# A change to a kernel

A Trainium2 kernel in Tile. Each change is traced through the code before it is run; then its result is given, and at the end why.

## The inputs

From the reference program:

~~~python
D_MODEL = 2048
BATCH = 1
SEQ = 256
DEPTH = 1
N_MEM = 256
D_MIX = 2 * D_MODEL
D_SSD = D_MIX // 2
D_SC = D_MIX - D_SSD
SSD_HEADDIM = 64
SSD_HEADS = D_SSD // SSD_HEADDIM
SSD_GROUPS = 4
SSD_STATE = 128
SSD_CONV = 4
SSD_CHUNK = 256
D_XBC = D_SSD + 2 * SSD_GROUPS * SSD_STATE
DT_MIN = 1e-3
DT_MAX = 1e-1
SC_CONV = 3
SC_GROUPS = 16
XA_HEADS = 4
XA_HEADDIM = 128
D_XA = XA_HEADS * XA_HEADDIM
D_FF = ((8 * D_MODEL + 3 * 256 - 1) // (3 * 256)) * 256
NORM_EPS = 1e-5
D_IN_PROJ = D_SSD + D_XBC + SSD_HEADS + 3 * D_SC
IN_SPLITS = [D_SSD,
             D_SSD + D_XBC,
             D_SSD + D_XBC + SSD_HEADS,
             D_SSD + D_XBC + SSD_HEADS + D_SC,
             D_SSD + D_XBC + SSD_HEADS + 2 * D_SC]
CHUNK = 64
Q_BLOCK = 128
HEAD_DIM = 64
N_HEADS_DIFF = D_MODEL // (4 * HEAD_DIM)
N_HEADS_SB = D_MODEL // (4 * HEAD_DIM)
N_HEADS_CH = D_MODEL // (4 * HEAD_DIM)
DIFF_WIDTH = N_HEADS_DIFF * 2 * HEAD_DIM
SB_WIDTH = N_HEADS_SB * HEAD_DIM
def setup_inputs(seed=0):
    out = dict(first_inputs(seed))
    for name, value in second_inputs(seed + 1).items():
        if name != "x":
            out[name + "_2"] = value
    return out
def setup_inputs(seed=0):
    import zlib
    import numpy as np
    out = dict(_drawn_inputs(seed))
    spreads = {}
    factors = {'d_skip': 6.176,
     'ssd_norm': 3.839,
     'sc_norm': 4.28,
     'mem_norm': 8.0,
     'norm_xa': 8.0,
     'norm_ffn': 4.111,
     'lambda_q2_2': 8.0,
     'lambda_k2_2': 7.822,
     'diff_subln_2': 2.747,
     'sb_norm_2': 2.841,
     'ch_norm_2': 2.889,
     'conv_b_2': 7.018,
     'lambda_q1_2': 64.0,
     'lambda_k1_2': 8.0,
     'ffn_norm_2': 3.43}
    for name, (base, spread) in spreads.items():
        noise = np.random.default_rng([zlib.crc32(name.encode()), seed]).standard_normal(out[name].shape)
        drawn = base * np.exp(spread * noise) if base else spread * noise
        out[name] = jnp.asarray(drawn.astype(out[name].dtype))
    for name, factor in factors.items():
        out[name] = (out[name] * factor).astype(out[name].dtype)
    return out
~~~

## The kernel

This version passes the check below.

~~~python
import math
from contextlib import ExitStack
import numpy as np
import concourse.bass as bass
import concourse.tile as tile
from concourse import mybir
from concourse._compat import with_exitstack
F32 = mybir.dt.float32
F32R = mybir.dt.float32r
I32 = mybir.dt.int32
AF = mybir.ActivationFunctionType
ALU = mybir.AluOpType
AX = mybir.AxisListType
P = 128
T = 256
D = 2048
NB = D // P
DFF = 5632
NFB = DFF // P
NXBC = 3072 // P
HEADS = 32
EPS = 1e-5
EPS2 = 1e-6
MASKED = -1e30
_PCOLS = [
    ("norm_mix", 16), ("norm_xa", 16), ("norm_ffn", 16), ("norm_final", 16), ("mem_norm", 16),
    ("attn_norm_2", 16), ("ffn_norm_2", 16), ("final_norm_2", 16),
    ("ssd_conv_w", 4 * NXBC), ("ssd_conv_b", NXBC), ("ssd_norm", 16), ("sc_norm", 16),
    ("sc_conv_w", 3 * 16), ("conv_w_2", 3 * NFB), ("conv_b_2", NFB),
    ("diff_subln_2", 1), ("sb_norm_2", 4), ("ch_norm_2", 4),
    ("dt_bias", HEADS), ("a_log", HEADS), ("d_skip", HEADS),
    ("lambda_q1_2", 64), ("lambda_k1_2", 64), ("lambda_q2_2", 64), ("lambda_k2_2", 64),
]
_POFF = {}
_n = 0
for _k, _w in _PCOLS:
    _POFF[_k] = _n
    _n += _w
NPAR = _n
NGAIN = 128
_CCOLS = [("ident", 128), ("triu", 128), ("ones", 128), ("triu2", 128), ("step", 128)]
_LCOLS = [("strict", 384), ("dist", 384)]
_COFF = {}
_n = 0
for _k, _w in _CCOLS:
    _COFF[_k] = _n
    _n += _w
NCST = _n
_WEIGHTS = {
    "w_in": (D, [(0, 2048, 512), (2048, 5120, 256), (5152, 11296, 256)]),
    "w_out": (2 * D, [(0, D, 256)]),
    "w_q": (D, [(0, 512, 256)]), "w_k": (D, [(0, 512, 256)]), "w_v": (D, [(0, 512, 512)]),
    "w_o": (512, [(0, D, 256)]),
    "w_gate": (D, [(0, DFF, 256)]), "w_up": (D, [(0, DFF, 256)]), "w_down": (DFF, [(0, D, 256)]),
    "w_qkv_2": (D, [(0, 2048, 256), (2048, 3072, 512), (3072, 4096, 256), (4096, 4608, 512),
                    (4608, 5632, 256), (5632, 6144, 512)]),
    "w_o_2": (D, [(0, D, 256)]),
    "w_gate_2": (D, [(0, DFF, 256)]), "w_up_2": (D, [(0, DFF, 256)]), "w_down_2": (DFF, [(0, D, 256)]),
}
def _tile_index(name, r0, c0):
    rows, parts = _WEIGHTS[name]
    n = 0
    for a, b, width in parts:
        per = rows * width // (1024 * P)
        if a <= c0 < b:
            return n + (c0 - a) // width * per + r0 * width // (1024 * P)
        n += (b - a) // width * per
    raise ValueError((name, r0, c0))
@with_exitstack
def block_kernel(ctx: ExitStack, tc: tile.TileContext, g: dict, out: bass.AP, dump=None):
    nc = tc.nc
    V, S, PE = nc.vector, nc.scalar, nc.tensor
    cp = ctx.enter_context(tc.tile_pool(name="cp", bufs=1))
    wp = ctx.enter_context(tc.tile_pool(name="wp", bufs=3))
    big = ctx.enter_context(tc.tile_pool(name="big", bufs=1))
    tp = ctx.enter_context(tc.tile_pool(name="tp", bufs=2))
    mmp = ctx.enter_context(tc.tile_pool(name="mmp", bufs=2, space=bass.MemoryType.PSUM))
    sdp = ctx.enter_context(tc.tile_pool(name="sdp", bufs=4, space=bass.MemoryType.PSUM))
    dr = ctx.enter_context(tc.tile_pool(name="dr", bufs=1, space=bass.MemoryType.DRAM))
    def r32(ap):
        return ap.bitcast(F32)
    def over(ap, n):
        return ap.unsqueeze(1).broadcast_to([ap.shape[0], n, ap.shape[1]])
    ident = cp.tile([P, P], F32, name="ident")
    nc.scalar.dma_start(ident, g["consts"][:, 0:P])
    gains = cp.tile([P, NGAIN], F32, name="gains")
    nc.scalar.dma_start(gains, g["params"][:, 0:NGAIN])
    cst = cp.tile([P, NCST - P], F32, name="cst")
    par = cp.tile([P, NPAR - NGAIN], F32, name="par")
    def C(name):
        o = _COFF[name] - P
        return cst[:, o:o + dict(_CCOLS)[name]]
    def pcol(name, j=0, n=1):
        o = _POFF[name] + j
        return gains[:, o:o + n] if o < NGAIN else par[:, o - NGAIN:o - NGAIN + n]
    ones = C("ones")
    triu1 = cst[:, 0:256]
    cbmask = cst[:, 0:384]
    cnt = [0]
    def nm(s):
        cnt[0] += 1
        return f"{s}_{cnt[0]}"
    def x_tile(tag, bufs):
        return big.tile([P, 4, 512], F32R, name=nm(tag), tag=tag, bufs=bufs)
    def q_tile(shape, name="q"):
        return big.tile(shape, F32, name=nm(name), tag="Q", bufs=8)
    def a_tile(dt=F32R):
        return big.tile([P, 4, 512], dt, name=nm("A"), tag="A", bufs=5)
    def v_tile():
        return big.tile([P, 4, 512], F32R, name=nm("V"), tag="V", bufs=3)
    def tmp(w, tag, bufs=2, dt=F32, parts=P):
        shape = [parts] + (list(w) if isinstance(w, (list, tuple)) else [w])
        return tp.tile(shape, dt, name=nm(tag), tag=tag, bufs=bufs)
    def bank(shape, pool=None, tag="sd"):
        return (pool or sdp).tile(shape, F32, name=nm(tag), tag=tag)
    def rsqrt(v, n):
        i = tmp(n, "rq_i", dt=I32)
        V.tensor_scalar(i, v.bitcast(I32), 1, None, ALU.arith_shift_right)
        V.tensor_scalar(i, i, -1.0, float(0x5F3759DF), ALU.mult, ALU.add)
        y = i.bitcast(F32)
        for it in range(3):
            w = tmp(n, "rq_w")
            V.tensor_tensor(w, y, y, ALU.mult)
            V.scalar_tensor_tensor(w, w, -0.5, v, ALU.mult, ALU.mult)
            y2 = tmp(n, "rq_y", bufs=4)
            V.scalar_tensor_tensor(y2, w, 1.5, y, ALU.add, ALU.mult)
            y = y2
        return y
    def mean_eps(ps, n, width, eps):
        v = tmp(n, "rq_v")
        V.tensor_scalar(v, ps, 1.0 / width, eps, ALU.mult, ALU.add)
        return v
    def tok_sums(sq_list, into, col):
        for h in range(2):
            PE.matmul(into[:, h, col:col + 1], sq_list[:, h * P:(h + 1) * P], ones[:, 0:1],
                      start=True, stop=True)
    def spread(r_tok_cols):
        ps = bank([P, 256])
        for h in range(2):
            dg = tmp(P, "diag")
            V.tensor_scalar(dg, ident, r_tok_cols[h], None, ALU.mult)
            PE.matmul(ps[:, h * P:(h + 1) * P], ones, dg, start=True, stop=True)
        return ps
    side = []
    rate = [1]
    def step():
        while side:
            try:
                next(side[0])
                return
            except StopIteration:
                side.pop(0)
    def tick():
        for _ in range(rate[0]):
            step()
    def flush():
        while side:
            step()
    def split_w(raw, shape):
        wh = wp.tile(shape, F32R, name=nm("wh"), tag="wh", bufs=3)
        wl = wp.tile(shape, F32R, name=nm("wl"), tag="wl", bufs=3)
        S.activation(wh, raw, AF.Copy)
        V.tensor_tensor(wl, raw, r32(wh), ALU.subtract)
        return wh, wl
    def load_w(w, r0, c0, nk, cols):
        raw = wp.tile([P, nk, cols], F32, name=nm("raw"), tag="raw", bufs=4)
        nc.sync.dma_start(raw, g[w][_tile_index(w, r0, c0)].rearrange("p (k n) -> p k n", k=nk))
        return split_w(raw, [P, nk, cols])
    def products(ps, wh, wl, xt, first, last):
        for j in range(2):
            for k in range(4):
                PE.matmul(ps[:, j, :], wh[:, k, j * P:(j + 1) * P], xt[:, k, :], start=first and k == 0, stop=False)
        for j in range(2):
            for k in range(4):
                PE.matmul(ps[:, j, 0:256], wl[:, k, j * P:(j + 1) * P], xt[:, k, 0:256],
                          start=False, stop=last and k == 3)
    def project_f(w, r0, c0, xts):
        ps = mmp.tile([P, 2, 512], F32, name=nm("mm"), tag="mm")
        nk = len(xts)
        for kt, xt in enumerate(xts):
            wh, wl = load_w(w, r0 + 512 * kt, c0, 4, 256)
            products(ps, wh, wl, xt, kt == 0, kt == nk - 1)
            tick()
        return ps
    def project_s(w, r0, c0, xt):
        ps = mmp.tile([P, 2, 256], F32, name=nm("mm"), tag="mm")
        wh, wl = load_w(w, r0, c0, 4, 256)
        for part, (a, o) in enumerate(((wh, 0), (wh, 256), (wl, 0))):
            for j in range(2):
                for k in range(4):
                    PE.matmul(ps[:, j, :], a[:, k, j * P:(j + 1) * P], xt[:, k, o:o + 256],
                              start=part == 0 and j == 0 and k == 0, stop=part == 2 and j == 1 and k == 3)
        tick()
        return ps
    def total(ps):
        t = tmp((2, 256), "t2", 5)
        S.activation(t, ps[:, :, 256:512], AF.Copy)
        V.tensor_tensor(t, ps[:, :, 0:256], t, ALU.add)
        return t
    def project_t(w, r0, c0, xts):
        ps = mmp.tile([P, 2, 512], F32, name=nm("mm"), tag="mm")
        nk = 2 * len(xts)
        for kt in range(nk):
            wh, wl = load_w(w, r0 + 256 * kt, c0, 2, 512)
            xt = xts[kt // 2]
            for t in range(2):
                for kk in range(2):
                    k = 2 * (kt % 2) + kk
                    hi = xt[:, k, t * P:(t + 1) * P]
                    lo = xt[:, k, 256 + t * P:256 + (t + 1) * P]
                    PE.matmul(ps[:, t, :], hi, wh[:, kk, :], start=kt == 0 and kk == 0, stop=False)
                    PE.matmul(ps[:, t, :], lo, wh[:, kk, :], start=False, stop=False)
                    PE.matmul(ps[:, t, :], hi, wl[:, kk, :], start=False, stop=kt == nk - 1 and kk == 1)
            tick()
        return [ps[:, 0, :], ps[:, 1, :]]
    def split_scaled(dst, j, src, gcol):
        S.activation(dst[:, j, 0:256], src, AF.Copy, scale=gcol)
        V.scalar_tensor_tensor(dst[:, j, 256:512], src, gcol, r32(dst[:, j, 0:256]), ALU.mult, ALU.subtract)
    def split_plain(dst, j, n, src):
        S.activation(dst[:, j:j + n, 0:256], src, AF.Copy)
        V.tensor_tensor(dst[:, j:j + n, 256:512], src, r32(dst[:, j:j + n, 0:256]), ALU.subtract)
    class Norm:
        def __init__(self, gain=None):
            self.acc = None
            self.gain = gain
        def add(self, blk, src):
            sq = tmp((2, 256), "t2", 5)
            if self.gain is None:
                S.activation(sq, src, AF.Square)
            else:
                for j in range(2):
                    S.activation(sq[:, j, :], src[:, j, :], AF.Square, scale=pcol(self.gain, blk + j))
            if self.acc is None:
                self.acc = tp.tile([P, 256], F32, name=nm("ssq"), tag="ssq", bufs=2)
                V.tensor_tensor(self.acc, sq[:, 0, :], sq[:, 1, :], ALU.add)
            else:
                V.tensor_tensor(self.acc, self.acc, sq[:, 0, :], ALU.add)
                V.tensor_tensor(self.acc, self.acc, sq[:, 1, :], ALU.add)
        def sums(self):
            ps = bank([P, 2, 1])
            tok_sums(self.acc, ps, 0)
            return ps[:, :, 0]
    def keep_tok(y, name):
        t = tp.tile([P, 2], F32, name=nm(name), tag="rtok", bufs=4)
        V.tensor_copy(t, y)
        return t
    def keep_spread(r_tok, mult=None):
        ps = spread([r_tok[:, h:h + 1] for h in range(2)])
        t = tp.tile([P, 256], F32, name=nm("rB"), tag="rB", bufs=2)
        S.activation(t, ps, AF.Copy)
        return t
    def finish_norm(nrm, eps):
        r = keep_tok(rsqrt(mean_eps(nrm.sums(), 2, D, eps), 2), "rtok")
        return r, keep_spread(r)
    def dbg(name, ap):
        if dump is not None and name in dump:
            nc.sync.dma_start(dump[name], ap)
    def flat(t):
        return t.rearrange("p a b -> p (a b)")
    def norm_heads(ops, nh, eps, gains, dst):
        wd_h = 512 // nh
        ss = tmp((2, nh), "hss")
        for t in range(2):
            sq = tmp((2, 256), "t2", 5)
            S.activation(flat(sq), ops[t], AF.Square)
            V.tensor_reduce(ss[:, t, :], flat(sq).rearrange("p (h d) -> p h d", d=wd_h), AX.X, ALU.add)
            yield
        r = rsqrt(mean_eps(flat(ss), 2 * nh, wd_h, eps), 2 * nh)
        yield
        o = q_tile([P, 2, 512], "o")
        for t in range(2):
            V.tensor_tensor(o[:, t, :].rearrange("p (h d) -> p h d", d=wd_h),
                            ops[t].rearrange("p (h d) -> p h d", d=wd_h),
                            r[:, t * nh:(t + 1) * nh].unsqueeze(2).broadcast_to([P, nh, wd_h]), ALU.mult)
        yield
        for b in range(2):
            ps = bank([P, 2, 256])
            for j in range(2):
                for t in range(2):
                    c = (2 * b + j) * P
                    PE.transpose(ps[:, j, t * P:(t + 1) * P], o[:, t, c:c + P], ident)
            for j in range(2):
                split_scaled(dst, 2 * b + j, ps[:, j, :], gains[2 * b + j])
            yield
    xts = []
    nrm = Norm()
    def next_x(n):
        xin = q_tile([P, 4, 256], "xin")
        for b in range(2):
            s_ = slice(2 * b, 2 * b + 2)
            nc.scalar.dma_start(xin[:, s_, :], g["x"][n][:, s_, :])
        xt = x_tile("X", 4)
        for j in range(4):
            split_scaled(xt, j, xin[:, j, :], pcol("norm_mix", 4 * n + j))
        for b in range(2):
            nrm.add(4 * n + 2 * b, xin[:, 2 * b:2 * b + 2, :])
        xts.append(xt)
    def first_groups(c0):
        pss = [mmp.tile([P, 2, 512], F32, name=nm("mm"), tag="mm") for _ in range(2)]
        for kt in range(4):
            next_x(kt)
            if kt == 1:
                nc.scalar.dma_start(cst, g["consts"][:, P:NCST])
                nc.scalar.dma_start(par, g["params"][:, NGAIN:NPAR])
            for i, ps in enumerate(pss):
                wh, wl = load_w("w_in", 512 * kt, c0 + 256 * i, 4, 256)
                products(ps, wh, wl, xts[kt], kt == 0, kt == 3)
        return pss
    xpad = [cp.tile([P, 2, 259], F32, name=f"xpad{i}") for i in range(2)]
    for t in xpad:
        nc.gpsimd.memset(t[:, :, 0:3], 0.0)
    pad_i = [0]
    def next_pad():
        pad_i[0] += 1
        return xpad[pad_i[0] % 2]
    def conv_silu(c0, blk0, dst, pss=None):
        for b in range(2):
            xp = next_pad()
            ps = pss[b] if pss else project_f("w_in", 0, c0 + 256 * b, xts)
            V.tensor_tensor(xp[:, :, 3:259], total(ps), over(rB, 2), ALU.mult)
            acc = tmp((2, 256), "t2", 5)
            for j in range(2):
                blk = blk0 + 2 * b + j
                tap = [pcol("ssd_conv_w", i * NXBC + blk) for i in range(4)]
                S.activation(acc[:, j, :], xp[:, j, 0:256], AF.Identity, scale=tap[0],
                             bias=pcol("ssd_conv_b", blk))
                for i in range(1, 4):
                    V.scalar_tensor_tensor(acc[:, j, :], xp[:, j, i:i + 256], tap[i], acc[:, j, :],
                                           ALU.mult, ALU.add)
            S.activation(dst[:, 2 * b:2 * b + 2, :], acc, AF.Silu)
    dt = cp.tile([P, 2, 32], F32, name="dt")
    acs_t = cp.tile([P, 2, 32], F32, name="acs_t")
    acs_dram = dr.tile([32, 256], F32, name="acs_dram")
    def time_steps():
        wd = wp.tile([P, 16, 32], F32, name="wd", tag="raw", bufs=4)
        nc.scalar.dma_start(wd, g["w_dt"].rearrange("p (k n) -> p k n", k=16))
        wdh, wdl = split_w(wd, [P, 16, 32])
        dps = bank([P, 512])
        for k in range(16):
            if k % 8 == 7:
                yield
            xt = xts[k // 4]
            PE.matmul(dps[0:32, :], wdh[:, k, :], xt[:, k % 4, :], start=k == 0, stop=False)
            PE.matmul(dps[0:32, 0:256], wdl[:, k, :], xt[:, k % 4, 0:256], start=False, stop=k == 15)
        dpt = tmp((2, 256), "t2", 5)
        S.activation(dpt[0:32, 0, :], dps[0:32, 256:512], AF.Copy)
        V.tensor_tensor(dpt[0:32, 0, :], dps[0:32, 0:256], dpt[0:32, 0, :], ALU.add)
        yield
        dps = bank([P, 2, 32])
        for t in range(2):
            PE.transpose(dps[:, t, :], dpt[0:32, 0, t * P:(t + 1) * P], ident[0:32, 0:32])
        dtw = tp.tile([P, 8, 2, 32], F32, name="dtw", tag="t2", bufs=5)
        z = dtw[:, 0, :, :]
        for t in range(2):
            V.scalar_tensor_tensor(z[:, t, :], dps[:, t, :], r_tok[:, t:t + 1], pcol("dt_bias", 0, HEADS),
                                   ALU.mult, ALU.add)
        yield
        e = dtw[:, 1, :, :]
        S.activation(e, z, AF.Abs)
        S.activation(e, e, AF.Exp, scale=-1.0)
        s = dtw[:, 2, :, :]
        V.tensor_scalar(s, e, 2.0, None, ALU.add)
        V.reciprocal(s, s)
        V.tensor_tensor(s, s, e, ALU.mult)
        yield
        s2 = dtw[:, 3, :, :]
        V.tensor_tensor(s2, s, s, ALU.mult)
        q = dtw[:, 4, :, :]
        V.tensor_scalar(q, s2, 1.0 / 17, None, ALU.mult)
        for c in (15, 13, 11, 9, 7, 5, 3):
            V.scalar_tensor_tensor(q, q, 1.0 / c, s2, ALU.add, ALU.mult)
        V.scalar_tensor_tensor(q, q, 1.0, s, ALU.add, ALU.mult)
        V.tensor_scalar(z, z, 0.0, None, ALU.max)
        V.scalar_tensor_tensor(dt, q, 2.0, z, ALU.mult, ALU.add)
        yield
        ea = tmp(32, "dt_ea", 1)
        S.activation(ea, pcol("a_log", 0, HEADS), AF.Exp)
        dA = dtw[:, 5, :, :]
        V.scalar_tensor_tensor(dA, dt, -1.0, over(ea, 2), ALU.mult, ALU.mult)
        yield
        aps = bank([P, 256])
        PE.matmul(aps[0:32, :], dA[:, 0, :], triu1, start=True, stop=False)
        PE.matmul(aps[0:32, 128:256], dA[:, 1, :], triu1[:, 0:128], start=False, stop=True)
        acs = tmp((2, 256), "t2", 5)[:, 0, :]
        V.tensor_copy(acs[0:32, :], aps[0:32, :])
        nc.scalar.dma_start(acs_dram, acs[0:32, :])
        tps = bank([P, 2, 32])
        PE.matmul(tps[:, 0, :], triu1[:, 0:128], dA[:, 0, :], start=True, stop=True)
        PE.matmul(tps[:, 1, :], ones, dA[:, 0, :], start=True, stop=False)
        PE.matmul(tps[:, 1, :], triu1[:, 0:128], dA[:, 1, :], start=False, stop=True)
        V.tensor_copy(acs_t, tps)
    pss = first_groups(4096)
    r_tok, rB = finish_norm(nrm, EPS)
    side.append(time_steps())
    BC = []
    for i in range(2):
        t = q_tile([P, 4, 256], "BC")
        conv_silu(4096 + 512 * i, 16 + 4 * i, t, None if i else pss)
        BC.append(t)
    Bt, Ct = BC
    zx = []
    for gi in range(4):
        zt = a_tile(F32)
        banks = project_t("w_in", 0, 512 * gi, xts)
        for t in range(2):
            S.activation(zt[:, t, :], banks[t], AF.Silu, scale=r_tok[:, t:t + 1])
        xs = zt.rearrange("p a b -> p (a b)")[:, 1024:2048].rearrange("p (a b) -> p a b", a=4)
        conv_silu(2048 + 512 * gi, 4 * gi, xs)
        zx.append((zt, xs))
    def ssd_group(gi):
        zt, xs = zx[gi]
        cps = bank([P, 384])
        PE.matmul(cps[:, 0:256], Bt[:, gi, 0:128], Ct[:, gi, :], start=True, stop=True)
        PE.matmul(cps[:, 256:384], Bt[:, gi, 128:256], Ct[:, gi, 128:256], start=True, stop=True)
        cb = tmp(384, "w384", 3)
        V.tensor_tensor(cb, cps, cbmask, ALU.mult)
        yield
        xdt = q_tile([P, 2, 512], "xdt")
        xsd = q_tile([P, 2, 512], "xsd")
        for t in range(2):
            ps = bank([P, 512])
            for j in range(4):
                PE.transpose(ps[:, j * P:(j + 1) * P], xs[:, j, t * P:(t + 1) * P], ident)
            p8 = ps.rearrange("p (h d) -> p h d", d=64)
            V.tensor_tensor(xdt[:, t, :].rearrange("p (h d) -> p h d", d=64), p8,
                            dt[:, t, 8 * gi:8 * gi + 8].unsqueeze(2).broadcast_to([P, 8, 64]), ALU.mult)
            V.tensor_tensor(xsd[:, t, :].rearrange("p (h d) -> p h d", d=64), p8,
                            pcol("d_skip", 8 * gi, 8).unsqueeze(2).broadcast_to([P, 8, 64]), ALU.mult)
            yield
        yps = [bank([P, 512]) for _ in range(2)]
        for pr in range(4):
            h0 = 8 * gi + 2 * pr
            row = tmp((2, 256), "t2", 5)
            nc.scalar.dma_start(row, acs_dram[h0:h0 + 2, :].partition_broadcast(P))
            dec = tmp((2, 384), "dec")
            for i in range(2):
                V.tensor_scalar(dec[:, i, 0:256], row[:, i, :], acs_t[:, 0, h0 + i:h0 + i + 1], 0.0,
                                ALU.subtract, ALU.min)
                V.tensor_scalar(dec[:, i, 256:384], row[:, i, 128:256], acs_t[:, 1, h0 + i:h0 + i + 1], 0.0,
                                ALU.subtract, ALU.min)
            S.activation(dec, dec, AF.Exp)
            yield
            V.tensor_tensor(dec, dec, over(cb, 2), ALU.mult)
            for i in range(2):
                c = 64 * (2 * pr + i)
                PE.matmul(yps[0][:, c:c + 64], dec[:, i, 0:128], xdt[:, 0, c:c + 64], start=True, stop=True)
                PE.matmul(yps[1][:, c:c + 64], dec[:, i, 128:256], xdt[:, 0, c:c + 64], start=True, stop=False)
                PE.matmul(yps[1][:, c:c + 64], dec[:, i, 256:384], xdt[:, 1, c:c + 64], start=False, stop=True)
            yield
        ss = tmp(2, "ss")
        for t in range(2):
            V.tensor_tensor(xsd[:, t, :], yps[t], xsd[:, t, :], ALU.add)
            V.tensor_tensor(xsd[:, t, :], xsd[:, t, :], r32(zt[:, t, :]), ALU.mult)
            junk = tmp((2, 256), "t2", 5)
            S.activation(flat(junk), xsd[:, t, :], AF.Square, accum_out=ss[:, t:t + 1])
            yield
        rg = rsqrt(mean_eps(ss, 2, 512, EPS), 2)
        yield
        yt = a_tile()
        for t in range(2):
            V.tensor_scalar(xsd[:, t, :], xsd[:, t, :], rg[:, t:t + 1], None, ALU.mult)
        yield
        for b in range(2):
            ps = bank([P, 2, 256])
            for j in range(2):
                for t in range(2):
                    c = (2 * b + j) * P
                    PE.transpose(ps[:, j, t * P:(t + 1) * P], xsd[:, t, c:c + P], ident)
            for j in range(2):
                split_scaled(yt, 2 * b + j, ps[:, j, :], pcol("ssd_norm", 4 * gi + 2 * b + j))
            yield
        ys.append(yt)
    rB2 = tp.tile([P, 256], F32, name="rB2", tag="t1", bufs=1)
    V.tensor_tensor(rB2, rB, rB, ALU.mult)
    def sc_norm(j, u):
        ops = []
        for t in range(2):
            ps = bank([P, 512])
            for i in range(4):
                PE.transpose(ps[:, i * P:(i + 1) * P], u[:, i, t * P:(t + 1) * P], ident)
            ops.append(ps)
        yield
        vt = a_tile() if j == 3 else v_tile()
        yield from norm_heads(ops, 4, EPS, [pcol("sc_norm", 4 * j + i) for i in range(4)], vt)
        vs.append(vt)
    def sc_group(j):
        cu = q_tile([P, 4, 258], "cu")
        nc.gpsimd.memset(cu[:, :, 0:2], 0.0)
        u = q_tile([P, 4, 256], "u")
        for b in range(2):
            V.tensor_tensor(u[:, 2 * b:2 * b + 2, :], total(project_f("w_in", 0, 5152 + 512 * j + 256 * b, xts)),
                            over(rB2, 2), ALU.mult)
        for b in range(2):
            V.tensor_tensor(cu[:, 2 * b:2 * b + 2, 2:258], total(project_f("w_in", 0, 9248 + 512 * j + 256 * b, xts)),
                            u[:, 2 * b:2 * b + 2, :], ALU.mult)
            for i in (2 * b, 2 * b + 1):
                blk = 4 * j + i
                tap = [pcol("sc_conv_w", t * 16 + blk) for t in range(3)]
                S.activation(u[:, i, :], cu[:, i, 0:256], AF.Copy, scale=tap[0])
                for t in (1, 2):
                    V.scalar_tensor_tensor(u[:, i, :], cu[:, i, t:t + 256], tap[t], u[:, i, :], ALU.mult, ALU.add)
        for b in range(2):
            s_ = slice(2 * b, 2 * b + 2)
            V.tensor_tensor(u[:, s_, :], u[:, s_, :], over(rB, 2), ALU.mult)
            V.tensor_tensor(u[:, s_, :], total(project_f("w_in", 0, 7200 + 512 * j + 256 * b, xts)), u[:, s_, :],
                            ALU.mult)
        side.append(sc_norm(j, u))
    flush()
    ys, vs = [], []
    for j in range(4):
        side.append(ssd_group(j))
        sc_group(j)
    H = []
    for n in range(4):
        ht = q_tile([P, 4, 256], "h")
        nc.sync.dma_start(ht, g["x"][n])
        H.append(ht)
    def add_res(n, w, r0, acts, after=None):
        for b in range(2):
            s_ = slice(2 * b, 2 * b + 2)
            if len(acts) == 1:
                ps = project_s(w, r0, 512 * n + 256 * b, acts[0])
                V.tensor_tensor(H[n][:, s_, :], H[n][:, s_, :], ps, ALU.add)
            else:
                ps = project_f(w, r0, 512 * n + 256 * b, acts)
                for part in range(2):
                    V.tensor_tensor(H[n][:, s_, :], H[n][:, s_, :], ps[:, :, 256 * part:256 * part + 256], ALU.add)
            if after is not None:
                after(n, b, H[n][:, s_, :])
    class NextX:
        def __init__(self, gain, norms):
            self.tiles = []
            self.gain = gain
            self.norms = norms
        def __call__(self, n, b, src):
            if b == 0:
                self.tiles.append(x_tile("X", 4))
            for j in range(2):
                split_scaled(self.tiles[n], 2 * b + j, src[:, j, :], self.gain(4 * n + 2 * b + j))
            for nrm in self.norms:
                nrm.add(4 * n + 2 * b, src)
    mts = []
    mem_r = {}
    def memory():
        nrm_m = Norm()
        for n in range(4):
            src = q_tile([P, 4, 256], "mem")
            nc.scalar.dma_start(src, g["mem"][n])
            yield
            mt = a_tile()
            for b in range(2):
                for j in (2 * b, 2 * b + 1):
                    split_scaled(mt, j, src[:, j, :], pcol("mem_norm", 4 * n + j))
                nrm_m.add(4 * n + 2 * b, src[:, 2 * b:2 * b + 2, :])
                yield
            mts.append(mt)
        mem_r["tok"], mem_r["B"] = finish_norm(nrm_m, EPS)
    while len(ys) < 4:
        step()
    for n in range(4):
        add_res(n, "w_out", 0, ys)
    flush()
    side.append(memory())
    nrm = Norm()
    nx = NextX(lambda j: pcol("norm_xa", j), [nrm])
    xts = nx.tiles
    for n in range(4):
        add_res(n, "w_out", 2048, vs, nx)
    flush()
    rm_tok, rmB = mem_r["tok"], mem_r["B"]
    r_tok, rB = finish_norm(nrm, EPS)
    for n in range(4):
        dbg(f"h1_{n}", H[n])
    kf = q_tile([P, 4, 256], "kf")
    for b in range(2):
        V.tensor_tensor(kf[:, 2 * b:2 * b + 2, :], total(project_f("w_k", 0, 256 * b, mts)), over(rmB, 2),
                        ALU.mult)
    qf = q_tile([P, 4, 256], "qf")
    for b in range(2):
        V.tensor_tensor(qf[:, 2 * b:2 * b + 2, :], total(project_f("w_q", 0, 256 * b, xts)), over(rB, 2),
                        ALU.mult)
    scale = 128.0 ** -0.5
    pTs = []
    def xa_softmax():
        sps, pts = [], []
        for h in range(4):
            ps = bank([P, 2, 256])
            for t in range(2):
                PE.matmul(ps[:, t, :], qf[:, h, t * P:(t + 1) * P], kf[:, h, :], start=True, stop=True)
            sps.append(ps)
        yield
        for ps in sps:
            mx = tmp(2, "mx")
            V.tensor_reduce(mx, ps, AX.X, ALU.max)
            V.tensor_scalar(mx, mx, -scale, None, ALU.mult)
            pt = tmp((2, 256), "t2", 5)
            sm = tmp(2, "sm")
            for t in range(2):
                S.activation(pt[:, t, :], ps[:, t, :], AF.Exp, bias=mx[:, t:t + 1], scale=scale,
                             accum_out=sm[:, t:t + 1])
            V.reciprocal(sm, sm)
            for t in range(2):
                V.tensor_scalar(pt[:, t, :], pt[:, t, :], sm[:, t:t + 1], None, ALU.mult)
            pts.append(pt)
            yield
        for h, pt in enumerate(pts):
            ps = bank([P, 2, 256])
            for m in range(2):
                for t in range(2):
                    PE.transpose(ps[:, m, t * P:(t + 1) * P], pt[:, t, m * P:(m + 1) * P], ident)
            if h % 2 == 0:
                pT2 = q_tile([P, 4, 256], "pT")
            pT = pT2[:, 2 * (h % 2):2 * (h % 2) + 2, :]
            S.activation(pT, ps, AF.Copy)
            pTs.append(pT)
            yield
    rate[0] = 2
    side.append(xa_softmax())
    vm = q_tile([P, 2, 512], "vm")
    banks = project_t("w_v", 0, 0, mts)
    for t in range(2):
        S.activation(vm[:, t, :], banks[t], AF.Copy, scale=rm_tok[:, t:t + 1])
    flush()
    rate[0] = 1
    ot = a_tile()
    for b in range(2):
        ps = bank([P, 2, 256])
        for j in range(2):
            h = 2 * b + j
            for m in range(2):
                PE.matmul(ps[:, j, :], vm[:, m, h * P:(h + 1) * P], pTs[h][:, m, :], start=m == 0, stop=m == 1)
        split_plain(ot, 2 * b, 2, ps)
    nrm = Norm()
    nx = NextX(lambda j: pcol("norm_ffn", j), [nrm])
    xts = nx.tiles
    for n in range(4):
        add_res(n, "w_o", 0, [ot], nx)
    r_tok, rB = finish_norm(nrm, EPS)
    for n in range(4):
        dbg(f"h2_{n}", H[n])
    def feed_forward(wg, wu, wd_, rB, xts, conv, after):
        groups = [[0, 1, 2, 3], [4, 5, 6, 7], [8, 9, 10]]
        for gi, grp in enumerate(groups):
            acts = []
            for f in grp:
                sg = q_tile([P, 4, 256], "sg")
                for b in range(2):
                    s_ = slice(2 * b, 2 * b + 2)
                    gt = total(project_f(wg, 0, 512 * f + 256 * b, xts))
                    if not conv:
                        V.tensor_tensor(gt, gt, over(rB, 2), ALU.mult)
                        S.activation(sg[:, s_, :], gt, AF.Silu)
                        continue
                    xp = next_pad()
                    V.tensor_tensor(xp[:, :, 3:259], gt, over(rB, 2), ALU.mult)
                    gt = tmp((2, 256), "t2", 5)
                    for j in range(2):
                        blk = 4 * f + 2 * b + j
                        tap = [pcol("conv_w_2", i * NFB + blk) for i in range(3)]
                        S.activation(gt[:, j, :], xp[:, j, 1:257], AF.Identity, scale=tap[0],
                                     bias=pcol("conv_b_2", blk))
                        for i in (1, 2):
                            V.scalar_tensor_tensor(gt[:, j, :], xp[:, j, 1 + i:257 + i], tap[i], gt[:, j, :],
                                                   ALU.mult, ALU.add)
                    S.activation(sg[:, s_, :], gt, AF.Silu)
                at = a_tile()
                for b in range(2):
                    s_ = slice(2 * b, 2 * b + 2)
                    V.tensor_tensor(sg[:, s_, :], sg[:, s_, :], over(rB, 2), ALU.mult)
                    V.tensor_tensor(sg[:, s_, :], total(project_f(wu, 0, 512 * f + 256 * b, xts)), sg[:, s_, :],
                                    ALU.mult)
                    split_plain(at, 2 * b, 2, sg[:, s_, :])
                acts.append(at)
            for n in range(4):
                add_res(n, wd_, 2048 * gi, acts, after if gi == 2 else None)
    nrm1, nrm2 = Norm(), Norm("norm_final")
    gg = cp.tile([P, 16], F32, name="gg")
    V.tensor_tensor(gg, pcol("norm_final", 0, 16), pcol("attn_norm_2", 0, 16), ALU.mult)
    nx = NextX(lambda j: gg[:, j:j + 1], [nrm1, nrm2])
    feed_forward("w_gate", "w_up", "w_down", rB, xts, False, nx)
    for n in range(4):
        dbg(f"h3_{n}", H[n])
    r1 = keep_tok(rsqrt(mean_eps(nrm1.sums(), 2, D, EPS), 2), "r1")
    m2 = tmp(2, "m2")
    V.tensor_tensor(m2, nrm2.sums(), r1, ALU.mult)
    V.tensor_tensor(m2, m2, r1, ALU.mult)
    r2 = rsqrt(mean_eps(m2, 2, D, EPS2), 2)
    r_tok = tp.tile([P, 2], F32, name="r12", tag="rtok", bufs=4)
    V.tensor_tensor(r_tok, r1, r2, ALU.mult)
    rB = keep_spread(r_tok)
    r1B = keep_spread(r1)
    xts = nx.tiles
    wqkv = "w_qkv_2"
    lc = q_tile([P, 2, 384], "lc")
    nc.scalar.dma_start(lc, g["masks"])
    strict, dist = lc[:, 0, :], lc[:, 1, :]
    lam = cp.tile([P, 4], F32, name="lam")
    for i in range(2):
        pr = tmp(64, "lamp", 1)
        V.tensor_tensor(pr, pcol(f"lambda_q{i + 1}_2", 0, 64), pcol(f"lambda_k{i + 1}_2", 0, 64), ALU.mult)
        V.tensor_reduce(lam[:, i:i + 1], pr, AX.X, ALU.add)
    S.activation(lam[:, 0:2], lam[:, 0:2], AF.Exp)
    lam_init = 0.8 - 0.6 * math.exp(-0.3 * 0)
    V.scalar_tensor_tensor(lam[:, 2:3], lam[:, 1:2], -lam_init, lam[:, 0:1], ALU.add, ALU.subtract)
    nlam = lam[:, 2:3]
    subg = cp.tile([P, 1], F32, name="subg")
    V.tensor_scalar(subg, pcol("diff_subln_2"), 1.0 - lam_init, None, ALU.mult)
    def qk_group(c0, dst, qscale):
        for b in range(2):
            V.scalar_tensor_tensor(dst[:, 2 * b:2 * b + 2, :], total(project_f(wqkv, 0, c0 + 256 * b, xts)), qscale,
                                   over(rB, 2), ALU.mult, ALU.mult)
    def v_group(c0, dst):
        banks = project_t(wqkv, 0, c0, xts)
        for t in range(2):
            S.activation(dst[:, t, :], banks[t], AF.Copy, scale=r_tok[:, t:t + 1])
    def view(t, o, a, b):
        return flat(t)[:, o:o + a * b].rearrange("p (a b) -> p a b", a=a)
    KH = ((0, 0, 128), (1, 128, 256))
    def probs_T(w, dstw):
        ps = bank([P, 384])
        for i in range(3):
            PE.transpose(ps[:, i * P:(i + 1) * P], w[:, i * P:(i + 1) * P], ident)
        S.activation(dstw, ps, AF.Copy)
    def times_v(ops, c, wT, v, vc, width):
        PE.matmul(ops[0][:, c:c + width], wT[:, 0:128], v[:, 0, vc:vc + width], start=True, stop=True)
        PE.matmul(ops[1][:, c:c + width], wT[:, 128:256], v[:, 0, vc:vc + width], start=True, stop=False)
        PE.matmul(ops[1][:, c:c + width], wT[:, 256:384], v[:, 1, vc:vc + width], start=False, stop=True)
    def softmax_parts(sc, n, sm, mx):
        for t, c, w in KH:
            V.tensor_reduce(mx[:, t, :], sc[:, :, c:c + w], AX.X, ALU.max, negate=True)
            for i in range(n):
                S.activation(sc[:, i, c:c + w], sc[:, i, c:c + w], AF.Exp, bias=mx[:, t, i:i + 1],
                             accum_out=sm[:, t, i:i + 1])
        V.reciprocal(sm, sm)
    def diff_heads(half, vv):
        ops = None
        for hh in range(4):
            h = 4 * half + hh
            sc = tmp((2, 384), "dec")
            for c in range(2):
                rows = slice(64 * c, 64 * c + 64)
                ps = bank([P, 384])
                PE.matmul(ps[:, 0:128], qa8[rows, h, 0:128], ka8[rows, h, 0:128], start=True, stop=True)
                PE.matmul(ps[:, 128:384], qa8[rows, h, 128:256], ka8[rows, h, 0:256], start=True, stop=True)
                V.scalar_tensor_tensor(sc[:, c, :], dist, float(2.0 ** -(h + 1)), ps, ALU.mult, ALU.add)
            yield
            sm, mx = tmp((2, 2), "sm2"), tmp((2, 2), "mx2")
            softmax_parts(sc, 2, sm, mx)
            yield
            wt = tmp(384, "w384", 3)
            for t, c, w in KH:
                V.tensor_scalar(sc[:, 1, c:c + w], sc[:, 1, c:c + w], sm[:, t, 1:2], nlam, ALU.mult, ALU.mult)
                V.scalar_tensor_tensor(wt[:, c:c + w], sc[:, 0, c:c + w], sm[:, t, 0:1], sc[:, 1, c:c + w],
                                       ALU.mult, ALU.add)
            yield
            wT = tmp(384, "w384", 3)
            probs_T(wt, wT)
            yield
            if hh == 0:
                ops = [bank([P, 512]) for _ in range(2)]
            times_v(ops, P * hh, wT, vv, P * hh, P)
            yield
        yt = v_tile()
        yield from norm_heads(ops, 4, EPS, [subg] * 4, yt)
        y2.append(yt)
    qa, ka, va = a_tile(F32), a_tile(F32), a_tile(F32)
    qa8, ka8 = view(qa, 0, 8, 256), view(ka, 0, 8, 256)
    y2 = []
    for half in range(2):
        qk_group(512 * half, qa8[:, 4 * half:4 * half + 4, :], 0.125)
        qk_group(1024 + 512 * half, ka8[:, 4 * half:4 * half + 4, :], 1.0)
        vv = view(va, 1024 * half, 2, 512)
        v_group(2048 + 512 * half, vv)
        side.append(diff_heads(half, vv))
    qkb, vqc = a_tile(F32), a_tile(F32)
    qb, kb = view(qkb, 0, 4, 256), view(qkb, 1024, 4, 256)
    vb, qc = view(vqc, 0, 2, 512), view(vqc, 1024, 4, 256)
    qk_group(3072, qb, 0.125)
    qk_group(3584, kb, 1.0)
    v_group(4096, vb)
    def sb_heads():
        ops = [bank([P, 512]) for _ in range(2)]
        for quad in range(2):
            zts, ets = [], []
            for pr in range(2):
                zt = q_tile([P, 2, 384], "zt")
                et = q_tile([P, 2, 384], "et")
                for i in range(2):
                    h = 4 * quad + 2 * pr + i
                    rows = slice(64 * i, 64 * i + 64)
                    ps = bank([P, 384])
                    PE.matmul(ps[:, 0:256], kb[rows, h // 2, 0:128], qb[rows, h // 2, :], start=True, stop=True)
                    PE.matmul(ps[:, 256:384], kb[rows, h // 2, 128:256], qb[rows, h // 2, 128:256],
                              start=True, stop=True)
                    V.tensor_tensor(zt[:, i, :], ps, strict, ALU.add)
                S.activation(et, zt, AF.Abs)
                S.activation(et, et, AF.Exp, scale=-1.0)
                zts.append(zt)
                ets.append(et)
                yield
            for pr in range(2):
                S.activation(ets[pr], ets[pr], AF.Ln, bias=1.0)
                V.scalar_tensor_tensor(ets[pr], zts[pr], 0.0, ets[pr], ALU.max, ALU.add)
                yield
            for pr in range(2):
                zt = zts[pr]
                for i in range(2):
                    L = ets[pr][:, i, :]
                    ps = bank([P, 384])
                    PE.matmul(ps[:, 0:256], C("step"), L[:, 0:256], start=True, stop=False)
                    PE.matmul(ps[:, 128:256], ones, L[:, 256:384], start=False, stop=True)
                    PE.matmul(ps[:, 256:384], C("step"), L[:, 256:384], start=True, stop=True)
                    V.tensor_tensor(zt[:, i, :], zt[:, i, :], ps, ALU.subtract)
                S.activation(zt, zt, AF.Exp)
                yield
                for i in range(2):
                    h = 4 * quad + 2 * pr + i
                    times_v(ops, 64 * h, zt[:, i, :], vb, 64 * h, 64)
                yield
        yt = v_tile()
        yield from norm_heads(ops, 8, EPS2, [pcol("sb_norm_2", j) for j in range(4)], yt)
        y2.append(yt)
    side.append(sb_heads())
    kvc = a_tile(F32)
    kc, vc = view(kvc, 0, 4, 256), view(kvc, 1024, 2, 512)
    qk_group(4608, qc, 0.125)
    qk_group(5120, kc, 1.0)
    v_group(5632, vc)
    rel = g["rel"]
    def ch_heads():
        ops = [bank([P, 512]) for _ in range(2)]
        for pr in range(4):
            bt = q_tile([P, 2, 384], "bt")
            for t, c, w in KH:
                nc.scalar.dma_start(bt[:, :, c:c + w],
                                    bass.AP(tensor=rel.tensor, offset=2 * pr * 511 + 128,
                                            ap=[[1, P], [511, 2], [1, w]]))
                V.memset(bt[0:64, :, c:c + 64], MASKED)
            sc = tmp((2, 384), "dec")
            for i in range(2):
                rows = slice(64 * i, 64 * i + 64)
                ps = bank([P, 384])
                PE.matmul(ps[:, 0:128], qc[rows, pr, 0:128], kc[rows, pr, 0:128], start=True, stop=True)
                PE.matmul(ps[:, 128:384], qc[rows, pr, 128:256], kc[rows, pr, 0:256], start=True, stop=True)
                for t, c, w in KH:
                    V.tensor_tensor(sc[:, i, c:c + w], ps[:, c:c + w], bt[:, i, c:c + w][:, ::-1], ALU.add)
            yield
            sm, mx = tmp((2, 2), "sm2"), tmp((2, 2), "mx2")
            softmax_parts(sc, 2, sm, mx)
            yield
            for i in range(2):
                h = 2 * pr + i
                for t, c, w in KH:
                    V.tensor_scalar(sc[:, i, c:c + w], sc[:, i, c:c + w], sm[:, t, i:i + 1], None, ALU.mult)
                wT = tmp(384, "w384", 3)
                probs_T(sc[:, i, :], wT)
                yield
                times_v(ops, 64 * h, wT, vc, 64 * h, 64)
                yield
        yt = a_tile()
        yield from norm_heads(ops, 8, EPS2, [pcol("ch_norm_2", j) for j in range(4)], yt)
        y2.append(yt)
    while len(y2) < 3:
        step()
    rate[0] = 2
    side.append(ch_heads())
    for n in range(4):
        for j in range(4):
            V.scalar_tensor_tensor(H[n][:, j, :], H[n][:, j, :], pcol("norm_final", 4 * n + j), r1B,
                                   ALU.mult, ALU.mult)
    y3 = y2[0:3]
    for n in range(4):
        add_res(n, "w_o_2", 0, y3)
    flush()
    nrm = Norm()
    nx = NextX(lambda j: pcol("ffn_norm_2", j), [nrm])
    xts = nx.tiles
    for n in range(4):
        add_res(n, "w_o_2", 1536, y2[3:4], nx)
    r_tok, rB = finish_norm(nrm, EPS2)
    for n in range(4):
        dbg(f"h4_{n}", H[n])
    nrm_f = Norm()
    outs = []
    def after2(n, b, src):
        nrm_f.add(4 * n + 2 * b, src)
        o = src
        for j in range(2):
            S.activation(o[:, j, :], src[:, j, :], AF.Copy, scale=pcol("final_norm_2", 4 * n + 2 * b + j))
        outs.append(o)
    feed_forward("w_gate_2", "w_up_2", "w_down_2", rB, xts, True, after2)
    rf = rsqrt(mean_eps(nrm_f.sums(), 2, D, EPS2), 2)
    rfB = keep_spread(rf)
    for n in range(4):
        for b in range(2):
            o = outs[2 * n + b]
            V.tensor_tensor(o, o, over(rfB, 2), ALU.mult)
            (nc.sync, nc.scalar)[b].dma_start(out[n][:, 2 * b:2 * b + 2, :], o)
def _tiled(w, width):
    nk = 1024 // width
    k = w.shape[0] // (nk * P)
    return (np.reshape(w, (k, nk, P, -1, width)).transpose(3, 0, 2, 1, 4)).reshape(-1, P, 1024)
def _blocks(a):
    return np.reshape(a, (T, 4, 4, P)).transpose(1, 3, 2, 0)
def _by_feature(a):
    return np.ascontiguousarray(np.reshape(a, (-1, P)).T)
def _on_all(a):
    return np.broadcast_to(np.reshape(a, (1, -1)), (P, np.size(a)))
def _consts():
    p = np.arange(P)[:, None]
    f = np.arange(P)[None, :]
    triu = (p <= f).astype(np.float32)
    strict = np.where(p >= f, MASKED, 0.0)
    parts = {"ident": p == f, "triu": triu, "ones": np.ones((P, P)), "triu2": triu, "step": p >= f,
             "strict": np.concatenate([strict, np.zeros((P, P)), strict], axis=1)}
    dist = []
    for q0, n in ((0, 128), (128, 256)):
        q = q0 + np.arange(P)[:, None]
        k = np.arange(n)[None, :]
        dist.append(np.where(k // 64 <= q // 64, -np.abs(q - k).astype(np.float64), MASKED))
    parts["dist"] = np.concatenate(dist, axis=1)
    return (np.concatenate([np.asarray(parts[n], np.float32) for n, _ in _CCOLS], axis=1),
            np.stack([np.asarray(parts[n], np.float32) for n, _ in _LCOLS], axis=1))
def _layout(inputs):
    a = {"x": _blocks(inputs["x"]), "mem": _blocks(inputs["mem"])}
    for n, (rows, parts) in _WEIGHTS.items():
        w = np.reshape(inputs[n], (rows, -1))
        a[n] = np.concatenate([_tiled(w[:, c0:c1], width) for c0, c1, width in parts])
    a["w_dt"] = np.reshape(inputs["w_in"], (16, P, -1))[:, :, 5120:5152].transpose(1, 0, 2).reshape(P, 512)
    wide = ("dt_bias", "a_log", "d_skip", "lambda_q1_2", "lambda_k1_2", "lambda_q2_2", "lambda_k2_2")
    a["params"] = np.concatenate([_on_all(inputs[n]) if n in wide else _by_feature(inputs[n])
                                  for n, _ in _PCOLS], axis=1)
    table = np.reshape(inputs["rel_bias_2"], (8, 192))
    a["rel"] = np.pad(table, ((0, 0), (255 - 63, 255 - 128)), mode="edge")
    a["consts"], a["masks"] = _consts()
    return {n: np.ascontiguousarray(v) for n, v in a.items()}
def kernel(**inputs):
    import concourse.bacc as bacc
    from concourse.bass_utils import run_bass_kernel_spmd
    nc = bacc.Bacc("TRN2", target_bir_lowering=False, num_devices=1)
    arrays, g = {}, {}
    for name, a in _layout(inputs).items():
        arrays[f"in_{name}_dram"] = a
        g[name] = nc.dram_tensor(f"in_{name}_dram", a.shape, mybir.dt.from_np(a.dtype), kind="ExternalInput").ap()
    out = nc.dram_tensor("out_0_dram", (4, P, 4, T), F32, kind="ExternalOutput").ap()
    with tile.TileContext(nc, schedule_with_timeline_sim=True) as tc:
        block_kernel(tc, g, out)
    r = run_bass_kernel_spmd(nc, [arrays], core_ids=[0])
    return r.results[0]["out_0_dram"].transpose(3, 0, 2, 1).reshape(1, T, D)
~~~

## The check

Each version is built for the chip and then run in the instruction-level simulator with its race detector on. The run must end, and the outputs must be finite and agree with the reference within bounds. A version can fail by a data race, a semaphore race, a deadlock, NaN or inf, wrong values, a read of memory that it has not written, or a refusal by the build. The simulator fills memory that was never written with NaN and refuses most reads of bytes that still belong to an earlier tile. Tile gives a tile its slot at its first write; tiles of one tag take their slots in the order in which the code first writes them, while other ready work may be reordered; a deadlock over slots is found when the kernel is built. The race detector takes semaphore waits and drains, with what follows from them, as order. Queue order serves between TensorE's matmuls and transposes, except in the row-tile case below; on another engine it does not order a compute instruction's write after an earlier compute instruction's read, whatever the distance. It also counts as data races, when nothing orders them, two engines on one PSUM bank and 32-partition quadrant, reads included; two matmuls from different row tiles of one tiling mode into one bank and quadrant; and two Pool instructions in which different Q7 cores both read or both write the same 16 partitions, the cores being counted from each operand's start partition. A wait on an engine's compute instruction covers its earlier compute instructions. Most reads of SBUF or PSUM bytes last written under another tensor's name are refused, padding included.

## Change 1, to the kernel above

~~~diff
--- before.py
+++ after.py
@@ -82,7 +82,6 @@
     def over(ap, n):
         return ap.unsqueeze(1).broadcast_to([ap.shape[0], n, ap.shape[1]])
     ident = cp.tile([P, P], F32, name="ident")
-    nc.scalar.dma_start(ident, g["consts"][:, 0:P])
     gains = cp.tile([P, NGAIN], F32, name="gains")
     nc.scalar.dma_start(gains, g["params"][:, 0:NGAIN])
     cst = cp.tile([P, NCST - P], F32, name="cst")
@@ -220,9 +219,10 @@
         S.activation(dst[:, j:j + n, 0:256], src, AF.Copy)
         V.tensor_tensor(dst[:, j:j + n, 256:512], src, r32(dst[:, j:j + n, 0:256]), ALU.subtract)
     class Norm:
-        def __init__(self, gain=None):
+        def __init__(self, gain=None, eng=None):
             self.acc = None
             self.gain = gain
+            self.eng = eng or V
         def add(self, blk, src):
             sq = tmp((2, 256), "t2", 5)
             if self.gain is None:
@@ -232,10 +232,10 @@
                     S.activation(sq[:, j, :], src[:, j, :], AF.Square, scale=pcol(self.gain, blk + j))
             if self.acc is None:
                 self.acc = tp.tile([P, 256], F32, name=nm("ssq"), tag="ssq", bufs=2)
-                V.tensor_tensor(self.acc, sq[:, 0, :], sq[:, 1, :], ALU.add)
+                self.eng.tensor_tensor(self.acc, sq[:, 0, :], sq[:, 1, :], ALU.add)
             else:
-                V.tensor_tensor(self.acc, self.acc, sq[:, 0, :], ALU.add)
-                V.tensor_tensor(self.acc, self.acc, sq[:, 1, :], ALU.add)
+                self.eng.tensor_tensor(self.acc, self.acc, sq[:, 0, :], ALU.add)
+                self.eng.tensor_tensor(self.acc, self.acc, sq[:, 1, :], ALU.add)
         def sums(self):
             ps = bank([P, 2, 1])
             tok_sums(self.acc, ps, 0)
@@ -283,28 +283,35 @@
                 split_scaled(dst, 2 * b + j, ps[:, j, :], gains[2 * b + j])
             yield
     xts = []
-    nrm = Norm()
+    nrm = Norm(eng=nc.gpsimd)
+    xins = []
     def next_x(n):
         xin = q_tile([P, 4, 256], "xin")
+        xt = x_tile("X", 4)
         for b in range(2):
             s_ = slice(2 * b, 2 * b + 2)
-            nc.scalar.dma_start(xin[:, s_, :], g["x"][n][:, s_, :])
-        xt = x_tile("X", 4)
+            (nc.sync, nc.scalar)[b if n < 1 else 0].dma_start(xin[:, s_, :], g["x"][n][:, s_, :])
         for j in range(4):
             split_scaled(xt, j, xin[:, j, :], pcol("norm_mix", 4 * n + j))
-        for b in range(2):
-            nrm.add(4 * n + 2 * b, xin[:, 2 * b:2 * b + 2, :])
         xts.append(xt)
+        xins.append(xin)
+    def add_x(n):
+        for b in range(2):
+            nrm.add(4 * n + 2 * b, xins[n][:, 2 * b:2 * b + 2, :])
     def first_groups(c0):
         pss = [mmp.tile([P, 2, 512], F32, name=nm("mm"), tag="mm") for _ in range(2)]
         for kt in range(4):
             next_x(kt)
-            if kt == 1:
+            if kt == 2:
+                nc.scalar.dma_start(ident, g["consts"][:, 0:P])
                 nc.scalar.dma_start(cst, g["consts"][:, P:NCST])
                 nc.scalar.dma_start(par, g["params"][:, NGAIN:NPAR])
             for i, ps in enumerate(pss):
                 wh, wl = load_w("w_in", 512 * kt, c0 + 256 * i, 4, 256)
                 products(ps, wh, wl, xts[kt], kt == 0, kt == 3)
+            if kt:
+                add_x(kt - 1)
+        add_x(3)
         return pss
     xpad = [cp.tile([P, 2, 259], F32, name=f"xpad{i}") for i in range(2)]
     for t in xpad:
@@ -618,8 +625,8 @@
     side.append(xa_softmax())
     vm = q_tile([P, 2, 512], "vm")
     banks = project_t("w_v", 0, 0, mts)
-    for t in range(2):
-        S.activation(vm[:, t, :], banks[t], AF.Copy, scale=rm_tok[:, t:t + 1])
+    S.activation(vm[:, 0, :], banks[0], AF.Copy, scale=rm_tok[:, 0:1])
+    V.tensor_scalar(vm[:, 1, :], banks[1], rm_tok[:, 1:2], None, ALU.mult)
     flush()
     rate[0] = 1
     ot = a_tile()
@@ -772,6 +779,10 @@
         vv = view(va, 1024 * half, 2, 512)
         v_group(2048 + 512 * half, vv)
         side.append(diff_heads(half, vv))
+    for n in range(4):
+        for j in range(4):
+            V.scalar_tensor_tensor(H[n][:, j, :], H[n][:, j, :], pcol("norm_final", 4 * n + j), r1B,
+                                   ALU.mult, ALU.mult)
     qkb, vqc = a_tile(F32), a_tile(F32)
     qb, kb = view(qkb, 0, 4, 256), view(qkb, 1024, 4, 256)
     vb, qc = view(vqc, 0, 2, 512), view(vqc, 1024, 4, 256)
@@ -825,8 +836,8 @@
     kc, vc = view(kvc, 0, 4, 256), view(kvc, 1024, 2, 512)
     qk_group(4608, qc, 0.125)
     qk_group(5120, kc, 1.0)
-    v_group(5632, vc)
     rel = g["rel"]
+    vc_there = []
     def ch_heads():
         ops = [bank([P, 512]) for _ in range(2)]
         for pr in range(4):
@@ -855,19 +866,19 @@
                 wT = tmp(384, "w384", 3)
                 probs_T(sc[:, i, :], wT)
                 yield
+                while not vc_there:
+                    yield
                 times_v(ops, 64 * h, wT, vc, 64 * h, 64)
                 yield
         yt = a_tile()
         yield from norm_heads(ops, 8, EPS2, [pcol("ch_norm_2", j) for j in range(4)], yt)
         y2.append(yt)
+    side.append(ch_heads())
+    rate[0] = 2
+    v_group(5632, vc)
+    vc_there.append(True)
     while len(y2) < 3:
         step()
-    rate[0] = 2
-    side.append(ch_heads())
-    for n in range(4):
-        for j in range(4):
-            V.scalar_tensor_tensor(H[n][:, j, :], H[n][:, j, :], pcol("norm_final", 4 * n + j), r1B,
-                                   ALU.mult, ALU.mult)
     y3 = y2[0:3]
     for n in range(4):
         add_res(n, "w_o_2", 0, y3)
~~~

### Trace

1. Hunks in order.
 - The `ident` load leaves the top of the kernel (cp tile, 128 columns).
 - `Norm` gains `eng`; its three adds go through `self.eng` (tags t2, ssq).
 - The first `nrm` uses `nc.gpsimd`. `next_x` creates `xt` earlier, and its loads go mostly to sync. The squares move to `add_x`, reading `xins[n]` (tag Q).
 - In `first_groups` the loads of ident, cst and par come at `kt == 2`. `add_x(kt - 1)` follows the products, and `add_x(3)` comes last.
 - `vm` half 1 moves from ScalarE to VectorE (second bank of an mm tile).
 - The `H` scaling by `r1B` moves up to after the two diff halves.
 - `ch_heads` is queued before `v_group(5632, vc)`, `rate[0]` becomes 2 there, and `vc_there` gates `times_v` (tags sd, dec, w384, Q, A).

2. Is `ident` read before it is loaded? `products` takes only `wh`, `wl`, `xt`. `split_scaled` takes `pcol("norm_mix", ...)`, which lies at columns 0 to 15 of `gains`, still loaded at the top. The first read of `ident` is in `spread`, reached from `finish_norm(nrm, EPS)` after `first_groups(4096)` returns. The load at kt 2 is emitted earlier under the same tile. The reads of `ones` in `tok_sums` and of `pcol("ssd_conv_w", ...)` also follow that return. Each tile has its own cp slot, so the later first write displaces nobody.

3. `add_x` trips: kt 0 adds nothing; kt 1 adds block 0; kt 2 adds 1; kt 3 adds 2; then `add_x(3)`. Each of the four blocks is added once, in two halves, and `xins[n]` exists because `next_x(kt)` appended it. The first call sets `self.acc` and the other seven accumulate. `nrm` is rebound later, but `add_x` is never called after that.

4. Are the Pool adds legal? Operands are `self.acc` [128,256] and `sq[:, j, :]`, all float32 in SBUF; no PSUM is touched. The Trainium skill, in its GPSIMD Engine Reference, warns that consecutive Pool instructions do not order different Q7 cores. Core k serves partitions 16k to 16k+15 of each operand, and every operand here starts at partition 0 with 128 rows, so each core rereads only its own part of `acc`. The waits across engines (ScalarE square to Pool add, Pool add to the matmul in `tok_sums`) come from tracked tile accesses. Reuse of a t2 slot waits for the Pool reader through the release.

5. Slots at the start: Q has 8 and holds four `xin` tiles, then two BC tiles, so longer-lived `xin` tiles need at most 6 even if none is released. X has 4 slots for four `xt`. ssq has 2 and takes one. For n = 0 one `xin` half comes by sync and the other by scalar, on disjoint columns 0:2 and 2:4. For n ≥ 1 both halves use sync, ahead of the raw loads of that trip. Those raw loads wait for earlier `split_w` work, which needs no later `xin`. The queue has no cycle. The memsets of `xpad` sit behind Pool adds, which only delays them.

6. `vm`: the mm tile is [128,2,512] float32, 4 KiB, two banks. `banks[0]` is read by ScalarE in the first bank, `banks[1]` by VectorE in the second. Could the two collide? They are different 2 KiB banks. VectorE takes one PSUM tensor and `rm_tok[:, 1:2]` as a float32 [P,1] scalar, with output in SBUF. `vm` is [P,2,512], and both halves are written before the matmuls of `ot`. The product equals what ScalarE gave with Copy and scale.

7. `H` scaling: does anybody read `H` unscaled between the new and the old place? Between them stand `qk_group`, `v_group`, `sb_heads` and the definition of `ch_heads`; none names `H`. The earlier `NextX` calls and the norm squares read `H` before the loop and are emitted before it. `add_res(n, "w_o_2", 0, y3)` still comes after. `r1B` has the second rB slot, and the next `keep_spread` is after w_o_2. The old loop is deleted, so the scale is applied once.

8. Generator counts. A `diff_heads` has 4·5 + 6 = 26 yields. Ticks: half 1 gives 8+8+8 = 24, the groups 3072, 3584 and 4096 give 24, and 4608 and 5120 give 16. That is 64, of which 52 go to the two diff generators and 12 to `sb_heads`. So diff is fully emitted by the fourth tick of group 4608, before `kc` first writes `kvc`, the sixth A tile for 5 slots; that part is unchanged.

9. `sb_heads` has 2·8 + 6 = 22 yields, so 10 remain. `v_group(5632, vc)` now ticks 8 times at rate 2, 16 steps. Ten serve sb. The eleventh ends it (`y2.append`), pops it and runs the first piece of `ch_heads`. Six ch steps fall inside `v_group`: scores of pair 0, softmax, `probs_T` for i 0, then three turns of `while not vc_there: yield`.

10. Can `times_v` be emitted before `vc` is written? The gate keeps it out until `vc_there.append(True)`, after the two `S.activation(dst[:, t, :], ...)` of `v_group`. `qc` and `kc` are fully written before `side.append(ch_heads())`. `rel`, `kc` and `vc` are bound before the generator runs. Could the gate loop for ever? Nothing calls `flush` or the `len(y2) < 3` loop before the append, and the ticks in `v_group` are finite.

11. PSUM with ch early: `ops` is only named at the start; its slots are taken at the first `times_v`. The score tiles and the `probs_T` bank are written first, and each is released by its evacuation. The projection holds mmp banks, apart from the four sdp banks. The evacuation of `vc` needs nothing from ch, so no cycle joins them. Row tiles of the scores (`rows` 0:64 and 64:128) go to separate `bank` tiles.

12. SBUF with ch early: Q holds four `H`, `lc` (last read in sb), then `o` and `bt`, whose writes follow sb in code order; this fits 8. Inside `v_group` ch takes one dec tile of 2 and one w384 of 3. The `wT` waits through the gate while ch makes no other w384 request. A later holds qkb, vqc, kvc and the ch `yt`, 4 of 5. V holds three `y2` tiles.

13. After `v_group`, `len(y2)` is already 3, in the order diff, diff, sb, so `y3 = y2[0:3]` is right. ch has 30 yields; 24 remain, and the 48 steps of the first w_o_2 pass plus `flush` complete it before `y2[3:4]` is read.

14. Weighing: every moved read has its writer emitted before it, and no slot demand forms a cycle. The riskiest new access is the read of `vc` by a `ch_heads` started inside `v_group`; `while not vc_there: yield` closes it. Next is the Pool accumulation, where equal start partitions rule out a collision of different Q7 cores on the same 16 partitions. The forecast is a pass.

Verdict before the run: it passes the check (chance of passing: 92 in 100).

### Result

The version passed the check.

## Why change 1 passed

A near version read memory that it had not written, or went out of bounds:

~~~text
RuntimeError: Attempt to read data for sbuf tensor A_2611_16131 (id: 2379) accessed memory that's potentially conflicting with
  - A_2276_14236 (line 107, id: 2089)
~~~

From that version to this one:

~~~diff
--- before.py
+++ after.py
@@ -838,4 +838,5 @@
     qk_group(5120, kc, 1.0)
     rel = g["rel"]
+    vc_there = []
     def ch_heads():
         ops = [bank([P, 512]) for _ in range(2)]
@@ -866,4 +867,6 @@
                 probs_T(sc[:, i, :], wT)
                 yield
+                while not vc_there:
+                    yield
                 times_v(ops, 64 * h, wT, vc, 64 * h, 64)
                 yield
@@ -874,4 +877,5 @@
     rate[0] = 2
     v_group(5632, vc)
+    vc_there.append(True)
     while len(y2) < 3:
         step()
~~~

The easiest place to break is `vc`. `side.append(ch_heads())` now comes before `v_group(5632, vc)`, and at `rate[0] = 2` the eight ticks of that group make 16 steps. Ten finish the yields of `sb_heads`. The eleventh starts `ch_heads`, and the thirteenth emits `probs_T` for the first head. Without a gate the fourteenth step would emit `times_v(ops, 64 * h, wT, vc, 64 * h, 64)`. That falls in the seventh tick, but `v_group` traces its two writes of `vc` only after the eighth. Such a read has no earlier writer in the trace to wait for.

`while not vc_there: yield` holds the generator through steps 14, 15 and 16. `vc_there.append(True)` follows both `S.activation(dst[:, t, :], ...)` writes, so every read of `vc` is traced behind them.

The near version differs only in those lines. Its message names `A_2611_16131`, likely `kvc`: the `kc` half was written, the `vc` half not, so those bytes were still last written under `A_2276_14236`, an earlier tile of tag A. The deciding order comes from the code. The refusal of such a read comes from the stated check and the message.

On a chip. No chip run of this version is shown, and a pass in the simulator leaves that open.

The trace in hindsight. The forecast was right. Steps 9 and 10 decided it: the count of 16 steps and the gate before `times_v`.

Step 13 is false in "24 remain": the six ch steps used three of the 30 counted yields and three gate yields, so 27 remain. The 48 steps still cover them.

Step 5 is false in "The memsets of `xpad` sit behind Pool adds": the memset loop runs before `pss = first_groups(4096)`, so the memsets are issued first.

The pass settles, for the simulator, the doubts over the Pool sums, the late `ident` load, the moved `H` scaling and the tag slots. No step rests on left-out lines.

To carry over. When a generator stepped from inside a producer's loop is queued before that producer has written its result, count the steps the loop gives it and check that a gate, set after the last write, stands before the first read.
